# One hybrid layer step: four token mixers, gated feed-forward, final norm

A Trainium2 kernel in raw Bass, and a series of changes to it. Each change is traced through the code, then its result is given.

The kernel streams weight tiles through a ring of four slots: SP loads `raw`, ACT writes the rounded part `wh`, DVE writes the remainder `wl`, and PE multiplies both parts into six PSUM banks, with `raw_landed`, `hi_ready`, `lo_ready` and `tile_used` ordering the four engines. These four walk the same tile numbers, and side work for the norms and the four mixers is hung on chosen tiles. A statistic is folded by DVE, its upper partitions are lifted by ACT, PE takes the mean in one of two spare banks and, except for `d_mean` and `a_mean`, ACT forms a root and DVE polishes it in `inv_root`. Most of the long convolution over the prompt runs on DVE as single steps spread over tiles by `STEPS`, each adding one tap of one block into `T1` behind the counter `conv_done`. The feed-forward part then runs mostly in a device loop, followed by the final norm over two halves of the tokens.

## The inputs

The reference program's inputs, by name, type and shape:

~~~text
x_prompt: float32 [1, 256, 2048]
x_sample: float32 [8, 4, 2048]
state_conv_a: float32 [1, 8, 30, 512]
state_pool: float32 [1, 8, 15, 512]
state_sconv: float32 [1, 8, 2, 512]
norm_mix_g: float32 [1, 2048]
w_in: float32 [1, 2048, 4096]
conv_a_w: float32 [1, 31, 512]
conv_a_b: float32 [1, 512]
ln_a_g: float32 [1, 512]
ln_a_b: float32 [1, 512]
pool_w: float32 [1, 4, 128, 128]
pool_scale: float32 [1, 512]
sconv_w: float32 [1, 3, 512]
sgu_ln_g: float32 [1, 512]
sgu_ln_b: float32 [1, 512]
sgu_w: float32 [1, 4, 128, 128]
sgu_b: float32 [1, 4, 128]
out_norm_g: float32 [1, 2048]
w_out: float32 [1, 2048, 2048]
norm_ffn_g: float32 [1, 2048]
w_gate: float32 [1, 2048, 5632]
w_up: float32 [1, 2048, 5632]
w_down: float32 [1, 5632, 2048]
final_norm_g: float32 [2048]
~~~

## The kernel

This version passes the check below. Parts that the changes do not touch are left out, as marked.

~~~python
from contextlib import ExitStack
import concourse.bass as bass
from concourse import mybir
from concourse.alu_op_type import AluOpType as ALU
ACT = mybir.ActivationFunctionType
F32 = mybir.dt.float32
F32R = mybir.dt.float32r
P = 128
D = 2048
KD = D // P
SEQ = 256
NB, NS = 8, 4
T = SEQ + NB * NS
GRP = 512
NG = GRP // P
F = 5632
NF = F // GRP
CW = 31
PW = 15
SW = 3
EPS = 1e-6
TK = 2
TILE = TK * GRP
RING = 4
BANKS = 6
XQ = 8
AHEAD = RING - 1
HALF_TILES, EARLY = 2, 6
GA, GS = CW - 1 + SEQ, CW - 1 + NS
PA, PS = PW + SEQ, PW + NS
CA, CS = SW - 1 + SEQ, SW - 1 + NS
GL, PL, CL = GA + NB * GS, PA + NB * PS, CA + NB * CS
A_VAL, A_GATE, POOL, C_H, C_B, C_C, D_U, D_V = range(8)
STRIPS = [A_GATE, A_VAL, POOL, D_V, D_U, C_H, C_C, C_B]
MIX_A, MIX_B, MIX_C, MIX_D = range(4)
OUT_GROUPS = [(0, (MIX_B, MIX_D)), (1, (MIX_B, MIX_D, MIX_C)), (2, (MIX_B, MIX_D, MIX_C)), (3, (MIX_B, MIX_D, MIX_C)),
              (0, (MIX_C, MIX_A)), (1, (MIX_A,)), (2, (MIX_A,)), (3, (MIX_A,))]
HALVES = GRP // (TK * P)
OUT_TILES = [(g, strip, m, half) for g, (strip, mixers) in enumerate(OUT_GROUPS) for m in mixers for half in range(HALVES)]
PER = D // (TK * P)
assert len(OUT_TILES) == (D // GRP) * PER
T_IN = 0
T_OUT = T_IN + len(STRIPS) * PER
T_G0 = T_OUT + (D // GRP) * PER
T_U0 = T_G0 + PER
T_LOOP = T_U0 + PER
PER_DN = GRP // (TK * P)
BODY = 2 * PER + (D // GRP) * PER_DN
T_END = T_LOOP + (NF - 1) * BODY
TILES = T_END + (D // GRP) * PER_DN
S_OUT = len(STRIPS)
S_G0 = S_OUT + len(OUT_GROUPS)
S_U0 = S_G0 + 1
S_LOOP = S_U0 + 1
S_BODY = 2 + D // GRP
S_END = S_LOOP + (NF - 1) * S_BODY
S_ALL = S_END + D // GRP
assert XQ == PER
assert S_BODY * NG % BANKS == 0 and BODY % RING == 0
VECS = [("norm_mix_g", KD), ("conv_a_b", NG), ("ln_a_g", NG), ("ln_a_b", NG), ("pool_scale", NG),
        ("sgu_ln_g", NG), ("sgu_ln_b", NG), ("out_norm_g", KD), ("norm_ffn_g", KD), ("final_norm_g", KD),
        ("sconv_w", SW * NG), ("conv_a_w", CW * NG)]
VROW, NV = {}, 0
for _name, _rows in VECS:
    VROW[_name] = NV
    NV += _rows
NORM = {n: i for i, n in enumerate(["s1", "b_rms", "d_var", "d_rms", "c_rms", "a_var", "a_rms", "s2"])}
TAKEN = {n: ("var_used", i + 1) for n, i in NORM.items()}
TAKEN.update({"d_mean": ("d_cent", 1), "a_mean": ("a_cent", 1)})
TAKEN.update({f"b{n}": ("b_out", n + 1) for n in range(NG)})
TAKEN.update({f"vt{n}": ("vt_ready", n + 1) for n in range(2)})
TAKEN.update({f"z{n}": ("z_biased", n + 1) for n in range(NG)})
MISC = ["s1", "b0", "b1", "b2", "b3", "d_mean", "b_rms", "d_var", "vt0", "vt1", "z0", "z1", "z2", "z3",
        "d_rms", "c_rms", "a_mean", "a_var", "a_rms", "s2", "s3a", "s3b"]
STATS = ["s1", "d_mean", "b_rms", "d_var", "d_rms", "c_rms", "a_mean", "a_var", "a_rms", "s2"]
MISC_AT = {name: i for i, name in enumerate(MISC)}
STEPS = {20: 2, 21: 4, 22: 5, 25: 2, 26: 2, 27: 2, 28: 1, 29: 5, 30: 5, 31: 1, 32: 1, 33: 1, 34: 1, 35: 2, 36: 3,
         40: 2, 41: 2, 42: 5, 43: 4, 44: 4, 45: 3, 46: 6, 47: 2, 48: 5, 49: 2, 50: 4, 51: 3, 53: 3, 54: 2, 55: 1,
         56: 2, 57: 1, 58: 2, 59: 2, 60: 5, 61: 4, 62: 3, 64: 3, 66: 5, 69: 3}
assert sum(STEPS.values()) == (CW - 1) * NG - 5
WARM = 9
HT = T // 2
PIECES = [(0, slice(0, 4)), (0, slice(4, 8)), (0, slice(8, 12)), (0, slice(12, 16)),
          (1, slice(0, 4)), (1, slice(4, 8)), (1, slice(8, 12)), (1, slice(12, 14)), (1, slice(14, 16))]
def group_end(g):
    return T_OUT + max(i for i, tile in enumerate(OUT_TILES) if tile[0] == g)
GROUP_AT = {group_end(g): g for g in range(len(OUT_GROUPS))}
Y_AT = {group_end(NG + m) + 1: m for m in range(D // GRP)}
ROOT_AT = {11: "s1", 37: "b_rms", 40: "d_var", 53: "d_rms", 67: "c_rms", 77: "a_var", 84: "a_rms", T_G0 + 5: "s2"}
IN_PAIR = ("b_rms", "c_rms", "a_rms")
LIFT_AT = {8: "s1", 32: "d_mean", 34: "b_rms", 37: "d_var", 50: "d_rms", 65: "c_rms", 70: "a_mean", 74: "a_var", 82: "a_rms", T_G0 + 2: "s2"}
def full_at(strip, n):
    return (NG - 1) * strip + n + 1
def use_of(strip, n):
    return NG * strip + n
def hybrid_step(nc, a, o):
    ctx = ExitStack()
    with ctx:
        def sb(name, cols, dt=F32):
            return ctx.enter_context(nc.sbuf_tensor(name, [P, cols], dt))
        def sem(name):
            return ctx.enter_context(nc.semaphore(name))
        def blocks(t, n=NG):
            return t.rearrange("p (n t) -> p n t", n=n)
        x_sb = sb("x_sb", KD * T)
        xh_sb, xl_sb = sb("xh_sb", KD * T, F32R), sb("xl_sb", KD * T, F32R)
        mh_sb, ml_sb = sb("mh_sb", KD * T, F32R), sb("ml_sb", KD * T, F32R)
        raw = sb("raw", RING * TILE)
        wh, wl = sb("wh", RING * TILE, F32R), sb("wl", RING * TILE, F32R)
        X = blocks(x_sb[:, :], KD)
        XH, XL = blocks(xh_sb[:, :], KD), blocks(xl_sb[:, :], KD)
        MH, ML = blocks(mh_sb[:, :], KD), blocks(ml_sb[:, :], KD)
        NT = NG * T
        work = sb("work", 5 * NT)
        T0, T1, T2 = (blocks(work[:, i * NT:(i + 1) * NT]) for i in range(3))
        t4_sq = work[:, 3 * NT:5 * NT]
        T4, SQ = blocks(t4_sq[:, 0:NT]), blocks(t4_sq[:, NT:2 * NT])
        vt_sb = sb("vt", 3 * GRP)
        vt = vt_sb[:, 0:2 * GRP].rearrange("p (c d) -> p c d", c=2)
        g_sb, p_sb, c_sb = sb("g_sb", NG * GL), sb("p_sb", NG * PL), sb("c_sb", NG * CL)
        G, PP, C = blocks(g_sb[:, :]), blocks(p_sb[:, :]), blocks(c_sb[:, :])
        SG = blocks(g_sb[:, 0:NT])
        PW_H, PW_L = (blocks(t[:, MIX_C * NT:MIX_C * NT + NG * P]) for t in (mh_sb, ml_sb))
        POOL_H, POOL_L = (t[:, MIX_A * NG:MIX_A * NG + NG, :] for t in (MH, ML))
        HU = blocks(p_sb[:, 0:NT])
        pair = sb("pair", 3 * T)
        LEV, LEV2 = blocks(t4_sq[:, 0:NG * PL]), blocks(vt_sb[:, 0:(NG - 1) * PL], NG - 1)
        B_SUM = blocks(pair[:, 0:2 * T], 2)
        WINDOWS = [t[:, 0:NB * NS * CW].rearrange("p (s r k) -> p s r k", s=NB, r=NS) for t in (t4_sq, vt_sb)]
        norm0 = sb("norm0", 3 * T)
        SETS = [[t[:, i * T:(i + 1) * T] for i in range(3)] for t in (norm0, pair)]
# ... lines 132 to 135 left out
        LOW, HIGH = slice(0, P // 2), slice(P // 2, P)
# ... lines 137 to 140 left out
        ZS, LAG = (vt_sb[:, 2 * GRP + i * NG * NB * NS:2 * GRP + (i + 1) * NG * NB * NS].rearrange("p (g s r) -> p g s r", g=NG, s=NB) for i in range(2))
        pw = sb("pw", NG * P)
        LIFTED = {name: pair[:, 2 * T:] if i < 2 else pw[:, 0:T] for i, name in enumerate(STATS)}
        brow = sb("brow", NG * P + NG * NS * NS)
        CORNER = brow[:, NG * P:].rearrange("p (g e) -> p g e", g=NG)
        inv = sb("inv", NG * PW)
        scrap, eps = sb("scrap", 1), sb("eps", 1)
        WT = blocks(wt[:, :])
        PWV, BROW, INV = blocks(pw[:, :]), blocks(brow[:, 0:NG * P]), blocks(inv[:, :])
        def v(name, b):
            return vec[:, VROW[name] + b:VROW[name] + b + 1]
        def tap(k, b):
            return v("conv_a_w", b * CW + k)
        def halves(buf, b, width, first, at, n):
            prompt = buf[:, b, at:at + first]
            sample = buf[:, b, width:].rearrange("p (s r) -> p s r", s=NB)[:, :, at:at + n]
            return prompt, sample
        def g_at(b, k):
            return halves(G, b, GA, SEQ, k, NS)
        def p_at(b, k):
            return halves(PP, b, PA, SEQ, k, NS)
        def c_at(b, k):
            return halves(C, b, CA, SEQ, k, NS)
        def two(t):
            return t[:, 0:SEQ], t[:, SEQ:T].rearrange("p (s r) -> p s r", s=NB)
        def over_blocks(t, n=NG):
            return t.unsqueeze(1).to_broadcast([P, n, T])
        def sample_windows(b):
            g = G[:, b, GA:]
            return bass.AP(g.tensor, g.offset, [g.ap[0], [GS, NB], [1, NS], [1, CW]])
        def sample_taps(b):
            w = vec[:, VROW["conv_a_w"] + b * CW:VROW["conv_a_w"] + b * CW + CW]
            return w.unsqueeze(1).unsqueeze(1).to_broadcast([P, NB, NS, CW])
        def squares_of(q):
            return (T1, T2, T4, SQ)[q // 2][:, q % 2 * TK:q % 2 * TK + TK, :]
        def last_square(b):
            return (T0, HU, SG, SQ)[b // NG][:, b % NG, :]
        GAINED = blocks(work[:, NT:4 * NT], 3 * NG)
        def gained(bs):
            return T0[:, bs.start - 3 * NG:bs.stop - 3 * NG, :] if bs.start >= 3 * NG else GAINED[:, bs, :]
        Y = x_sb[:, :].rearrange("p (h b t) -> p h b t", h=2, b=KD)
        TOKENS = [slice(h * HT, h * HT + HT) for h in range(2)]
        bank = [ctx.enter_context(nc.psum_tensor(f"bank{i}", [P, 512], F32)) for i in range(BANKS + 2)]
# ... lines 184 to 215 left out
        SEMS = {"b_out": b_out, "vt_ready": vt_ready, "var_used": var_used, "d_cent": d_cent, "a_cent": a_cent, "z_biased": z_biased}
        def w_rows(w, row, col):
            return w[row:row + TK * P, col:col + GRP].rearrange("(k p) n -> p k n", k=TK)
        def tile_source(t):
            if t < T_OUT:
                s, kt = divmod(t, PER)
                return w_rows(a["w_in"], kt * TK * P, STRIPS[s] * GRP)
            if t < T_G0:
                _, s, m, half = OUT_TILES[t - T_OUT]
                return w_rows(a["w_out"], m * GRP + half * TK * P, s * GRP)
            if t < T_U0:
                return w_rows(a["w_gate"], (t - T_G0) * TK * P, 0)
            if t < T_LOOP:
                return w_rows(a["w_up"], (t - T_U0) * TK * P, 0)
# ... lines 230 to 237 left out
        def w_down_rows(g, kt):
            return a["w_down"][bass.ds(g * GRP + kt * TK * P, TK * P), :].rearrange("(k p) n -> p k n", k=TK)
        def slot(buf, t):
            return buf[:, (t % RING) * TILE:(t % RING + 1) * TILE]
        class Chain:
            def __init__(self, eng, s):
                self.eng, self.s, self.n = eng, s, 0
            def __call__(self, ins):
                self.n += 1
                ins.then_inc(self.s, 1)
                self.eng.wait_ge(self.s, self.n)
        def misc_bank(name):
            return bank[BANKS + MISC_AT[name] % 2]
# ... lines 251 to 253 left out
            def load(t, src, lo_count, landed_in):
                if lo_count is not None:
                    sp.wait_ge(lo_ready, lo_count)
                sp.dma_start(slot(raw, t).rearrange("p (k n) -> p k n", k=TK), src).then_inc(raw_landed[landed_in], 16)
            def load_half(t, k, landed):
                half = slot(raw, t)[:, k * GRP:(k + 1) * GRP]
                sp.dma_start(half, tile_source(t)[:, k, :]).then_inc(landed, 16)
# ... lines 261 to 298 left out
        def _(pool):
# ... lines 300 to 320 left out
            V = T0[:, :, SEQ:T].rearrange("p g (s r) -> p g s r", s=NB)
            def lag_weights(l):
                return CORNER[:, :, NS * l::NS + 1].unsqueeze(2).to_broadcast([P, NG, NB, NS - l])
# ... lines 324 to 340 left out
        def _(act):
# ... lines 342 to 348 left out
            def hi_at(t):
                if t < TILES:
                    hi(t, 16 * (t // RING + 1), t - RING + 1 if t >= RING else None)
            def square(src, ready, count, prior=None):
                act.wait_ge(ready, count)
                if prior is not None:
                    act.wait_ge(stat_lo, STATS.index(prior) + 1)
                act.activation(SQ, src, ACT.Square).then_inc(squares, 1)
            def root(name):
                _, r, t = SETS[name in IN_PAIR]
                act.wait_ge(misc_full, MISC_AT[name] + 1)
                act.activation(r, misc_bank(name)[:, 0:T], ACT.Abs_reciprocal_sqrt, bias=eps[:, :]).then_inc(root_made, 1)
                act.wait_ge(root_made, NORM[name] + 1)
                act.activation(t, r, ACT.Square, scale=0.5 ** 0.5).then_inc(root_ready, 1)
            def lift(name):
                act.wait_ge(quartered, STATS.index(name) + 1)
                src = B_SUM if name in ("d_mean", "a_mean") else SQ
                act.activation(LIFTED[name][LOW, :], src[HIGH, 0, :], ACT.Copy).then_inc(lifted, 1)
            def mixer_hi(m, src):
# ... lines 368 to 371 left out
            def table(func):
                act.activation(scrap[:, :], ones_d[:, 0:1], func)
            def x_block(b):
                act.activation(XH[:, b, :], X[:, b, :], ACT.Copy, scale=v("norm_mix_g", b)).then_inc(x_hi, 1)
            def x_part(q):
                act.wait_ge(x_landed[q], 16)
                for b in range(q * TK, (q + 1) * TK):
                    x_block(b)
            def hi_half(t, k):
                act.wait_ge(*((first_landed[t], 16) if k == 0 else (raw_landed[t], 16)))
                half = slice(k * GRP, (k + 1) * GRP)
                act.activation(slot(wh, t)[:, half], slot(raw, t)[:, half], ACT.Copy).then_inc(first_hi if k == 0 else hi_ready, 1)
# ... lines 384 to 398 left out
            for t in range(T_LOOP):
# ... lines 400 to 407 left out
                if t == 5:
                    table(ACT.Abs_reciprocal_sqrt)
                if t in ROOT_AT:
                    root(ROOT_AT[t])
                if t == PER - 1:
                    for n in range(NG):
# ... lines 414 to 453 left out
                if t == 36:
                    square(T0, d_cent, 1, "b_rms")
                if t == 38:
                    mixer_hi(MIX_B, T2)
# ... lines 458 to 469 left out
                if t == 49:
                    square(T4, d_out, 2, "d_var")
                if t == 55:
                    mixer_hi(MIX_D, T4)
# ... lines 474 to 480 left out
                if t == 64:
                    square(T2, banks_free, use_of(S_OUT - 1, NG - 1) + 1, "d_rms")
                if t == 69:
                    mixer_hi(MIX_C, T2)
                if t == 73:
                    square(T1, a_cent, 1, "c_rms")
                if t == 78:
                    act.wait_ge(a_stored, 16)
# ... lines 489 to 495 left out
                if t == 81:
                    square(T1, a_out, NG, "a_var")
                if t == 85:
                    mixer_hi(MIX_A, T1)
                if t in Y_AT:
# ... lines 501 to 503 left out
                    if Y_AT[t] == NG - 1:
                        act.wait_ge(mix_lo[MIX_A], HALVES)
                    act.activation((T2, T4, SQ, T1)[Y_AT[t]], X[:, Y_AT[t] * NG:Y_AT[t] * NG + NG, :],
                                   ACT.Square).then_inc(x2_squares, 1)
                if t == T_U0:
# ... lines 509 to 513 left out
            def hidden_hi(count):
                for b in range(NG):
                    act.wait_ge(banks_free, count + b + 1)
                    act.activation(MH[:, b, :], HU[:, b, :], ACT.Copy).then_inc(h_hi, 1)
# ... lines 518 to 528 left out
            def last_squares(bs):
                for b in bs:
                    act.wait_ge(banks_free, use_of(S_END, b) + 1)
                    act.activation(last_square(b), X[:, b, :], ACT.Square).then_inc(last_sq, 1)
            def gain(m):
                for b in range(m * NG, m * NG + NG):
                    act.activation(gained(slice(b, b + 1))[:, 0, :], X[:, b, :], ACT.Copy, scale=v("final_norm_g", b)).then_inc(y_gained, 1)
# ... lines 536 to 546 left out
            for h, name in enumerate(("s3a", "s3b")):
                act.wait_ge(misc_full, MISC_AT[name] + 1)
                act.activation(SETS[0][1][:, TOKENS[h]], misc_bank(name)[:, TOKENS[h]], ACT.Abs_reciprocal_sqrt,
                               bias=eps[:, :]).then_inc(s3_root, 1)
            act.wait_ge(s3_root, 2)
            act.activation(SETS[0][2][:, TOKENS[1]], SETS[0][1][:, TOKENS[1]], ACT.Square, scale=0.5 ** 0.5).then_inc(polished[1], 1)
            act.wait_ge(sums, 1)
            gain(KD // NG - 1)
        @block.vector
        def _(dve):
            chain = Chain(dve, dve_chain)
            steps_done = [NG]
            def lo(t, count):
                dve.wait_ge(hi_ready, count)
                dve.tensor_tensor(slot(wl, t), slot(raw, t), slot(wh, t).bitcast(F32), ALU.subtract).then_inc(lo_ready, 1)
            def lo_at(t):
                if t < TILES:
                    lo(t, t + 1)
# ... lines 565 to 570 left out
            def in_block(strip, n):
                return strip_block(strip, n, (strip + 1) * PER - 1)
            def x_block(b):
                dve.wait_ge(x_hi, b + 1)
                dve.scalar_tensor_tensor(out=XL[:, b, :], in0=X[:, b, :], scalar=v("norm_mix_g", b),
                                         in1=XH[:, b, :].bitcast(F32), op0=ALU.mult, op1=ALU.subtract).then_inc(x_lo, 1)
            def x_part(q):
                for b in range(q * TK, (q + 1) * TK):
                    x_block(b)
            def lo_half(t, k):
                dve.wait_ge(*((first_hi, t + 1) if k == 0 else (hi_ready, t + 1)))
                half = slice(k * GRP, (k + 1) * GRP)
                dve.tensor_tensor(slot(wl, t)[:, half], slot(raw, t)[:, half], slot(wh, t)[:, half].bitcast(F32),
                                  ALU.subtract).then_inc(first_lo if k == 0 else lo_ready, 1)
            def inv_root(name, dst, k_set=0):
                _, r, t = SETS[k_set]
                k = NORM[name]
                dve.wait_ge(root_ready, k + 1)
                dve.scalar_tensor_tensor(out=t, in0=misc_bank(name)[:, 0:T], scalar=-EPS, in1=t, op0=ALU.add,
                                         op1=ALU.mult).then_inc(var_used, 1)
                dve.wait_ge(var_used, k + 1)
                chain(dve.scalar_tensor_tensor(out=dst, in0=t, scalar=1.5, in1=r, op0=ALU.add, op1=ALU.mult))
            def fold(dst, src, i):
                dve.tensor_tensor(dst[:, 0:2, :], src[:, 0:2, :], src[:, 2:4, :], ALU.add).then_inc(halved, 1)
                dve.wait_ge(halved, i)
                dve.tensor_tensor(dst[:, 0, :], dst[:, 0, :], dst[:, 1, :], ALU.add).then_inc(quartered, 1)
            def fold_across(dst, i):
                total, pair_of = dst[LOW, 0, :], stat[i % 2]
                dve.wait_ge(lifted, i)
                dve.tensor_tensor(total, total, LIFTED[STATS[i - 1]][LOW, :], ALU.add).then_inc(summed, 1)
                if i > 2:
                    dve.wait_ge(misc_full, MISC_AT[STATS[i - 3]] + 1)
                dve.wait_ge(summed, i)
                dve.tensor_copy(pair_of[LOW, :], total).then_inc(stat_hi, 1)
                dve.wait_ge(stat_hi, i)
                dve.tensor_tensor(pair_of[HIGH, :], total, pair_of[LOW, :].bitcast(F32), ALU.subtract).then_inc(stat_lo, 1)
            def scale_mixer(m, y, k_set):
                for b in range(NG):
                    dve.scalar_tensor_tensor(out=y[:, b, :], in0=y[:, b, :], scalar=v("out_norm_g", m * NG + b),
                                             in1=SETS[k_set][0], op0=ALU.mult, op1=ALU.mult).then_inc(scaled[m], 1)
            def mixer_lo(m, y):
                for h in range(HALVES):
                    bs, ms = slice(h * TK, h * TK + TK), slice(m * NG + h * TK, m * NG + h * TK + TK)
                    dve.wait_ge(mix_hi[m], h + 1)
                    dve.tensor_tensor(ML[:, ms, :], y[:, bs, :], MH[:, ms, :].bitcast(F32), ALU.subtract).then_inc(mix_lo[m], 1)
            def conv_steps(n):
                for i in range(steps_done[0], steps_done[0] + n):
                    k, b = divmod(i, NG)
                    src, acc = G[:, b, k:k + SEQ], T1[:, b, 0:SEQ]
                    dve.wait_ge(conv_done, i - NG + 1)
                    dve.scalar_tensor_tensor(out=acc, in0=src, scalar=tap(k, b), in1=acc, op0=ALU.mult,
                                             op1=ALU.add).then_inc(conv_done, 1)
                steps_done[0] += n
            def sample_products(b):
                if b >= 2:
                    dve.wait_ge(conv_s_sum, b - 1)
                dve.tensor_tensor(WINDOWS[b % 2], sample_windows(b), sample_taps(b), ALU.mult).then_inc(conv_s_prod, 1)
            def sample_sum(b):
                ys = T1[:, b, SEQ:].rearrange("p (s r) -> p s r", s=NB)
                dve.wait_ge(conv_s_prod, b + 1)
                dve.tensor_reduce(out=ys, in_=WINDOWS[b % 2], axis=mybir.AxisListType.X, op=ALU.add).then_inc(conv_s_sum, 1)
# ... lines 632 to 638 left out
            def pool_sums(dst, src, width):
                start = 2 * width - 1
                dve.tensor_tensor(dst[:, :, start:PL], src[:, :, start:PL], src[:, :, start - width:PL - width],
                                  ALU.add).then_inc(pool_level, 1)
# ... lines 643 to 655 left out
            def residual(b, src):
                dve.tensor_tensor(X[:, b, :], src[:, 0:T], X[:, b, :], ALU.add).then_inc(banks_free, 1)
            def hidden(n, src):
                dve.tensor_tensor(HU[:, n, :], src[:, 0:T], SG[:, n, :], ALU.mult).then_inc(banks_free, 1)
            def hidden_lo(b, count):
                dve.wait_ge(h_hi, count)
                dve.tensor_tensor(ML[:, b, :], HU[:, b, :], MH[:, b, :].bitcast(F32), ALU.subtract).then_inc(h_lo, 1)
# ... lines 663 to 680 left out
            for t in range(T_LOOP):
# ... lines 682 to 710 left out
                if t == 55:
                    for n in range(NG):
                        src, dst, ch = two(in_block(6, n)[:, 0:T]), c_at(n, SW - 1), two(T0[:, n, :])
                        dve.tensor_tensor(dst[0], src[0], ch[0], ALU.mult).then_inc(cin_ready, 1)
                        dve.tensor_tensor(dst[1], src[1], ch[1], ALU.mult).then_inc(banks_free, 1)
                if t == 63:
                    dve.wait_ge(c_scaled, 1)
                    for n in range(NG):
                        src = in_block(7, n)
                        dve.tensor_tensor(T2[:, n, :], src[:, 0:T], T2[:, n, :], ALU.mult).then_inc(banks_free, 1)
                if t == 73:
                    dve.wait_ge(misc_full, MISC_AT["a_mean"] + 1)
                    dve.tensor_tensor(T1, T1, over_blocks(misc_bank("a_mean")[:, 0:T]), ALU.add).then_inc(a_cent, 1)
                if t in GROUP_AT:
                    g = GROUP_AT[t]
                    strip = OUT_GROUPS[g][0]
                    for n in range(NG):
                        if g >= NG:
                            dve.wait_ge(banks_free, use_of(S_OUT + strip, n) + 1)
                        residual(strip * NG + n, strip_block(S_OUT + g, n, t))
                if t == 82:
                    dve.wait_ge(squares, 6)
                    fold(SQ, SQ, 9)
                lo_at(t + AHEAD)
                if t == 82:
                    fold_across(SQ, 9)
                if t in STEPS:
                    conv_steps(STEPS[t])
                if t == 5:
                    dve.wait_ge(x_squares, 4)
                    dve.tensor_tensor(T1, T1, T2, ALU.add).then_inc(x_added, 1)
                if t == 6:
                    dve.wait_ge(x_squares, 8)
                    dve.tensor_tensor(T4, T4, SQ, ALU.add).then_inc(x_added, 1)
                    dve.wait_ge(x_added, 2)
                    dve.tensor_tensor(T1, T1, T4, ALU.add).then_inc(x_added, 1)
                if t == 7:
                    dve.wait_ge(x_added, 3)
                    fold(SQ, T1, 1)
                if t == 8:
                    fold_across(SQ, 1)
                if t == 11:
                    inv_root("s1", s_bc[:, :])
                    chain(dve.tensor_tensor(s2_bc[:, :], s_bc[:, :], s_bc[:, :], ALU.mult))
                    dve.wait_ge(banks_free, use_of(0, NG - 1) + 1)
                    dve.tensor_tensor(T0, T0, over_blocks(s_bc[:, :]), ALU.mult).then_inc(gate_scaled, 1)
                if t == 14:
                    dve.wait_ge(gate_sig, 1)
                    dve.tensor_tensor(T0, T0, over_blocks(s_bc[:, :]), ALU.mult).then_inc(gate_ready, 1)
                if t == 17:
                    dve.wait_ge(banks_free, use_of(1, NG - 1) + 1)
                    sample_products(0)
                    sample_products(1)
                if t in (18, 19):
                    sample_sum(t - 18)
                    sample_products(t - 16)
                if t == 20:
                    sample_sum(2)
                    sample_sum(3)
                if t == 24:
                    dve.wait_ge(banks_free, use_of(2, NG - 1) + 1)
                    pool_sums(LEV, PP, 1)
                if t == 25:
                    dve.wait_ge(pool_level, 1)
                    pool_sums(LEV2, LEV[:, 1:, :], 2)
                if t == 26:
                    dve.wait_ge(pool_level, 2)
                    pool_sums(LEV[:, 2:, :], LEV2[:, 1:, :], 4)
                    dve.wait_ge(pool_level, 3)
                    pool_sums(LEV2[:, 2:, :], LEV[:, 3:, :], 8)
                if t == 27:
                    dve.wait_ge(pool_level, 4)
                    pool_heads()
                    for b in range(NG):
                        pool_mean(b)
                if t == 14:
                    dve.wait_ge(pw_hi, 1)
                    dve.tensor_tensor(PW_L, PWV, PW_H.bitcast(F32), ALU.subtract).then_inc(pw_lo, 1)
                if t == 28:
                    for h in range(HALVES):
                        bs = slice(h * TK, h * TK + TK)
                        dve.wait_ge(pooled_hi, h + 1)
                        dve.tensor_tensor(POOL_L[:, bs, :], T2[:, bs, :], POOL_H[:, bs, :].bitcast(F32), ALU.subtract).then_inc(pooled_lo, 1)
                if t == 32:
                    dve.wait_ge(banks_free, use_of(3, NG - 1) + 1)
                    fold(B_SUM, T0, 2)
                    conv_steps(1)
                    fold_across(B_SUM, 2)
                if t == 34:
                    dve.wait_ge(squares, 1)
                    fold(SQ, SQ, 3)
                    conv_steps(1)
                    fold_across(SQ, 3)
                if t == 35:
                    dve.wait_ge(misc_full, MISC_AT["d_mean"] + 1)
                    dve.tensor_tensor(T0, T0, over_blocks(misc_bank("d_mean")[:, 0:T]), ALU.add).then_inc(d_cent, 1)
                if t == 37:
                    dve.wait_ge(squares, 2)
                    fold(SQ, SQ, 4)
                    conv_steps(1)
                    fold_across(SQ, 4)
                if t == 37:
                    inv_root("b_rms", SETS[1][0], 1)
                    scale_mixer(MIX_B, T2, 1)
                if t == 40:
                    inv_root("d_var", SETS[0][0])
                if t == 41:
                    dve.tensor_tensor(T0, T0, over_blocks(SETS[0][0]), ALU.mult).then_inc(d_unit, 1)
                if t == 41:
                    mixer_lo(MIX_B, T2)
                if t in (46, 48):
                    bs = slice(t - 46, t - 44)
                    dve.wait_ge(mats_landed, 32)
                    for n in range(bs.start, bs.stop):
                        dve.wait_ge(misc_full, MISC_AT[f"z{n}"] + 1)
                        src, dst = (z.rearrange("p (c i) -> p c i", c=2) for z in (misc_bank(f"z{n}")[:, 0:SEQ], T2[:, n, 0:SEQ]))
                        dve.tensor_tensor(dst, src, BROW[:, n, :].unsqueeze(1).to_broadcast([P, 2, P]), ALU.add).then_inc(z_biased, 1)
                    dve.wait_ge(banks_free, use_of(4, bs.stop - 1) + 1)
                    dve.wait_ge(z_biased, bs.stop)
                    dve.wait_ge(zs_ready, 1)
                    dve.tensor_tensor(T4[:, bs, :], T4[:, bs, :], T2[:, bs, :], ALU.mult).then_inc(d_out, 1)
                if t == 50:
                    dve.wait_ge(squares, 3)
                    fold(SQ, SQ, 5)
                    conv_steps(1)
                    fold_across(SQ, 5)
                if t == 53:
                    inv_root("d_rms", SETS[0][0])
                if t == 54:
                    scale_mixer(MIX_D, T4, 0)
                if t == 56:
                    mixer_lo(MIX_D, T4)
                if t == 56:
                    dve.wait_ge(banks_free, use_of(6, NG - 1) + 1)
                if 57 <= t <= 58:
                    short_tap(t - 56)
                if t == 59:
                    dve.wait_ge(short_done, SW * NG)
                    dve.tensor_tensor(T2, T2, over_blocks(s_bc[:, :]), ALU.mult).then_inc(c_scaled, 1)
                if t == 65:
                    dve.wait_ge(squares, 4)
                    fold(SQ, SQ, 6)
                    conv_steps(1)
                    fold_across(SQ, 6)
                if t == 67:
                    inv_root("c_rms", SETS[1][0], 1)
                if t == 68:
                    scale_mixer(MIX_C, T2, 1)
                if t == 70:
                    mixer_lo(MIX_C, T2)
                if t == 70:
                    dve.wait_ge(conv_done, CW * NG)
                    dve.wait_ge(conv_s_bias, NG)
                    fold(B_SUM, T1, 7)
                    fold_across(B_SUM, 7)
                if t == 74:
                    dve.wait_ge(squares, 5)
                    fold(SQ, SQ, 8)
                    fold_across(SQ, 8)
                if t == 77:
                    inv_root("a_var", SETS[0][0])
                    dve.tensor_tensor(T1, T1, over_blocks(SETS[0][0]), ALU.mult).then_inc(a_unit, 1)
                if t == 80:
                    for n in range(NG):
                        dve.wait_ge(a_act, n + 1)
                        dve.tensor_tensor(T1[:, n, :], T1[:, n, :], SG[:, n, :], ALU.mult).then_inc(a_out, 1)
                if t == 84:
                    inv_root("a_rms", SETS[1][0], 1)
                    scale_mixer(MIX_A, T1, 1)
                if t == 86:
                    mixer_lo(MIX_A, T1)
                if t in Y_AT:
                    for b in range(Y_AT[t] * NG, Y_AT[t] * NG + NG):
                        dve.wait_ge(y_hi, b + 1)
                        dve.scalar_tensor_tensor(out=XL[:, b, :], in0=X[:, b, :], scalar=v("norm_ffn_g", b),
                                                 in1=XH[:, b, :].bitcast(F32), op0=ALU.mult,
                                                 op1=ALU.subtract).then_inc(y_lo, 1)
                if t == T_G0 + 1:
                    dve.wait_ge(x2_squares, 2)
                    dve.tensor_tensor(T2, T2, T4, ALU.add).then_inc(x2_added, 1)
                    dve.wait_ge(x2_squares, 4)
                    dve.tensor_tensor(SQ, SQ, T1, ALU.add).then_inc(x2_added, 1)
                if t == T_G0 + 2:
                    dve.wait_ge(x2_added, 2)
                    dve.tensor_tensor(SQ, SQ, T2, ALU.add).then_inc(x2_added, 1)
                    dve.wait_ge(x2_added, 3)
                    fold(SQ, SQ, 10)
                    fold_across(SQ, 10)
                if t == T_G0 + 5:
                    inv_root("s2", s_bc[:, :])
                if t == T_U0 - 1:
                    for n in range(NG):
# ... lines 903 to 949 left out
            for n in range(NG - 1):
                residual(s * NG + n, strip_block(S_END + s, n, t))
                if n == 1:
                    dve.wait_ge(sums, 1)
                    dve.wait_ge(last_sq, KD - NG + 1)
                    dve.tensor_tensor(one_sq, sum_sq, SQ[:, 0, :], ALU.add).then_inc(sums_dve, 1)
                if n == 2:
                    dve.wait_ge(last_sq, KD - NG + 2)
                    dve.wait_ge(sums_dve, 1)
                    dve.tensor_tensor(one_sq, one_sq, SQ[:, 1, :], ALU.add).then_inc(sums_dve, 1)
            src = strip_block(S_END + s, NG - 1, t)
            for h in range(2):
                dve.tensor_tensor(X[:, KD - 1, TOKENS[h]], src[:, TOKENS[h]], X[:, KD - 1, TOKENS[h]], ALU.add).then_inc(banks_free, 1)
            def halved_square():
                dve.wait_ge(s3_root, 1)
                r, t = (SETS[0][i][:, TOKENS[0]] for i in (1, 2))
                dve.scalar_tensor_tensor(out=t, in0=r, scalar=0.5, in1=r, op0=ALU.mult, op1=ALU.mult).then_inc(polished[0], 1)
            def times_var(h):
                dve.wait_ge(polished[h], 1)
                t = SETS[0][2][:, TOKENS[h]]
                dve.scalar_tensor_tensor(out=t, in0=misc_bank(("s3a", "s3b")[h])[:, TOKENS[h]], scalar=-EPS, in1=t,
                                         op0=ALU.add, op1=ALU.mult).then_inc(polished[h], 1)
            def last_root(h):
                dve.wait_ge(polished[h], 2)
                r, t = (SETS[0][i][:, TOKENS[h]] for i in (1, 2))
                dve.scalar_tensor_tensor(out=s_bc[:, TOKENS[h]], in0=t, scalar=1.5, in1=r, op0=ALU.add,
                                         op1=ALU.mult).then_inc(polished[h], 1)
# ... lines 977 to 995 left out
        def _(pe):
# ... lines 997 to 1002 left out
            def mean_of(name, weights=mean_g):
                M = into(name)
                pe.wait_ge(stat_lo, STATS.index(name) + 1)
                pe.matmul(M[:, 0:T], weights[:, :], stat[(STATS.index(name) + 1) % 2][:, :], start=True, stop=True).then_inc(misc_full, 1)
            def turn(name, parts):
                for out, in_ in parts:
                    last = pe.transpose(out, in_, ident[:, :])
                last.then_inc(misc_full, 1)
            def products(t, banks, moving, first, last, free_count, moving_ready=None):
                W_H, W_L = (slot(x, t).rearrange("p (k n) -> p k n", k=TK) for x in (wh, wl))
# ... lines 1013 to 1026 left out
            def strip_banks(strip):
                return [bank[use_of(strip, n) % BANKS] for n in range(NG)]
# ... lines 1029 to 1035 left out
            def by_kind(t, ks, hi_made, lo_made):
                W_H, W_L = (slot(x, t).rearrange("p (k n) -> p k n", k=TK) for x in (wh, wl))
# ... lines 1038 to 1043 left out
                pe.wait_ge(x_lo, last_x)
                for k in ks:
                    for n in range(NG):
                        pe.matmul(bank[n][:, 0:T], W_H[:, k, n * P:(n + 1) * P], XL[:, t * TK + k, :], start=False, stop=False)
                pe.wait_ge(*lo_made)
                for k in ks:
                    for n in range(NG):
                        mm = pe.matmul(bank[n][:, 0:T], W_L[:, k, n * P:(n + 1) * P], XH[:, t * TK + k, :], start=False, stop=False)
                return mm
            for t in range(HALF_TILES):
                by_kind(t, (0,), (first_hi, t + 1), (first_lo, t + 1))
                by_kind(t, (1,), (hi_ready, t + 1), (lo_ready, t + 1)).then_inc(tile_used, 1)
            for t in range(HALF_TILES, EARLY):
                by_kind(t, range(TK), (hi_ready, t + 1), (lo_ready, t + 1)).then_inc(tile_used, 1)
            for t in range(EARLY, T_LOOP):
                if t < T_OUT:
                    s, kt = divmod(t, PER)
                    tile(t, s, kt, PER, XH, XL, kt * TK, (x_lo, kt * TK + TK) if s == 0 else None)
                elif t < T_G0:
                    g, _, m, half = OUT_TILES[t - T_OUT]
                    kt, tiles = t - T_OUT - OUT_TILES.index((g, OUT_GROUPS[g][0], OUT_GROUPS[g][1][0], 0)), len(OUT_GROUPS[g][1]) * HALVES
                    tile(t, S_OUT + g, kt, tiles, MH, ML, m * NG + half * TK, (mix_lo[m], half + 1))
                else:
                    s, kt = divmod(t - T_G0, PER)
                    tile(t, S_G0 + s, kt, PER, XH, XL, kt * TK, (y_lo, kt * TK + TK) if s == 0 else None)
                if t == 10:
                    pe.wait_ge(const_ready, 5)
                    mean_of("s1", mean_d)
                if 29 <= t <= 30:
                    for b in (0, 1) if t == 29 else (2, 3):
                        M = into(f"b{b}")
                        if b == 0:
                            pe.wait_ge(pw_lo, 1)
                        pe.wait_ge(pooled_lo, b // TK + 1)
                        pe.matmul(M[:, 0:T], PW_H[:, b, :], POOL_H[:, b, :], start=True, stop=False)
                        pe.matmul(M[:, 0:T], PW_H[:, b, :], POOL_L[:, b, :], start=False, stop=False)
                        pe.matmul(M[:, 0:T], PW_L[:, b, :], POOL_H[:, b, :], start=False, stop=True).then_inc(misc_full, 1)
                if t == 34:
                    mean_of("d_mean")
                if t == 36:
                    mean_of("b_rms")
                if t == 39:
                    mean_of("d_var")
                if t == 43:
                    pe.wait_ge(vn_ready, NG)
                    for c in range(2):
                        M = into(f"vt{c}")
                        turn(f"vt{c}", [(M[:, b * P:(b + 1) * P], T0[:, b, c * P:(c + 1) * P]) for b in range(NG)])
                if t in (45, 47):
                    pe.wait_ge(vt_ready, 2)
                    pe.wait_ge(masked, 1)
                    for b in (0, 1) if t == 45 else (2, 3):
                        M, cols = into(f"z{b}"), slice(b * P, (b + 1) * P)
                        for c in range(2):
                            mm = pe.matmul(M[:, c * P:(c + 1) * P], vt[:, c, cols], WT[:, b, :], start=True, stop=True)
                        mm.then_inc(misc_full, 1)
                if t == 52:
                    mean_of("d_rms")
                if t == 66:
                    mean_of("c_rms")
                if t == 72:
                    mean_of("a_mean")
                if t == 76:
                    mean_of("a_var")
                if t == 83:
                    mean_of("a_rms")
                if t == T_G0 + 4:
                    mean_of("s2", mean_d)
            with pe.Fori(0, NF - 1) as g:
                for j in range(BODY):
                    t = T_LOOP + j
                    down = PER <= j < BODY - PER
                    if down:
                        i, kt = (j - PER) // PER_DN + 1, (j - PER) % PER_DN
                        tiles, xh, xl, base = PER_DN, MH, ML, kt * TK
                    else:
                        i, kt = (0, j) if j < PER else (S_BODY - 1, j - (BODY - PER))
                        tiles, xh, xl, base = PER, XH, XL, kt * TK
                    pe.wait_ge(lo_ready, g * BODY + (t + 1))
# ... lines 1123 to 1128 left out
            for h, name in enumerate(("s3a", "s3b")):
# ... lines 1130 to 1132 left out
                pe.wait_ge(last_sq, KD - 1)
                pe.matmul(M[:, ts], ones_d[:, :], SQ[:, NG - 2, ts], start=False, stop=False)
                pe.wait_ge(last_sq, KD + h)
                pe.matmul(M[:, ts], ones_d[:, :], SQ[:, NG - 1, ts], start=False, stop=True).then_inc(misc_full, 1)
def kernel(**inputs):
    import numpy as np
# ... lines 1139 to 1145 left out
    def history(name, width, new):
        h = np.asarray(inputs[name])[0].reshape(NB, width, NG, P).transpose(3, 2, 0, 1)
        return np.pad(h, ((0, 0), (0, 0), (0, 0), (0, new))).reshape(P, NG, NB * (width + new))
# ... lines 1149 to 1165 left out
    for name, x in host.items():
        x = np.ascontiguousarray(x)
        arrays[f"in_{name}"] = x
        ins[name] = nc.dram_tensor(f"in_{name}", x.shape, mybir.dt.from_np(x.dtype), kind="ExternalInput").ap()
    outs = {n: nc.dram_tensor(f"out_{n}", s, F32, kind="ExternalOutput").ap() for n, s in shapes.items()}
# ... lines 1171 to 1174 left out
        def last(r):
            r = r[..., -kept:]
            return np.ascontiguousarray(r.transpose(2, 3, 1, 0).reshape(1, -1, kept, GRP))
# ... lines 1178 to 1183 left out
~~~

## The check

Each version is built for the chip and then run in the instruction-level simulator with its race detector on. The run must end, and the outputs must be finite and agree with the reference within bounds. A version can fail by a data race (a PSUM bank conflict among them), a semaphore race, a deadlock, NaN or inf, wrong values, a read of memory that it has not written, or a refusal by the build. The simulator fills memory that was never written with NaN and refuses most reads of bytes that still belong to an earlier tile.

## Change 1, to the kernel above

~~~diff
--- before.py
+++ after.py
@@ -86,7 +86,7 @@
     return T_OUT + max(i for i, tile in enumerate(OUT_TILES) if tile[0] == g)
 GROUP_AT = {group_end(g): g for g in range(len(OUT_GROUPS))}
 Y_AT = {group_end(NG + m) + 1: m for m in range(D // GRP)}
-ROOT_AT = {11: "s1", 37: "b_rms", 40: "d_var", 53: "d_rms", 67: "c_rms", 77: "a_var", 84: "a_rms", T_G0 + 5: "s2"}
+ROOT_AT = {11: "s1", 36: "b_rms", 40: "d_var", 53: "d_rms", 67: "c_rms", 77: "a_var", 84: "a_rms", T_G0 + 5: "s2"}
 IN_PAIR = ("b_rms", "c_rms", "a_rms")
 LIFT_AT = {8: "s1", 32: "d_mean", 34: "b_rms", 37: "d_var", 50: "d_rms", 65: "c_rms", 70: "a_mean", 74: "a_var", 82: "a_rms", T_G0 + 2: "s2"}
 def full_at(strip, n):
@@ -804,13 +804,14 @@
                 if t == 35:
                     dve.wait_ge(misc_full, MISC_AT["d_mean"] + 1)
                     dve.tensor_tensor(T0, T0, over_blocks(misc_bank("d_mean")[:, 0:T]), ALU.add).then_inc(d_cent, 1)
+                if t == 36:
+                    inv_root("b_rms", SETS[1][0], 1)
                 if t == 37:
                     dve.wait_ge(squares, 2)
                     fold(SQ, SQ, 4)
                     conv_steps(1)
                     fold_across(SQ, 4)
                 if t == 37:
-                    inv_root("b_rms", SETS[1][0], 1)
                     scale_mixer(MIX_B, T2, 1)
                 if t == 40:
                     inv_root("d_var", SETS[0][0])
@@ -1080,7 +1081,7 @@
                         pe.matmul(M[:, 0:T], PW_L[:, b, :], POOL_H[:, b, :], start=False, stop=True).then_inc(misc_full, 1)
                 if t == 34:
                     mean_of("d_mean")
-                if t == 36:
+                if t == 35:
                     mean_of("b_rms")
                 if t == 39:
                     mean_of("d_var")
~~~

The change issues `mean_of("b_rms")`, its `root` and its `inv_root` one tile earlier each, at 35 on PE and 36 on ACT and DVE, leaving `scale_mixer(MIX_B, T2, 1)` at 37. Two things are to be checked: whether every wait on `misc_full`, `root_ready` and `var_used` is satisfiable in the new orders, and whether `B_SUM` and `LIFTED["d_mean"]` are finished with before `SETS[1]` is written.

`misc_full` rises in `MISC` order, where `d_mean` is entry 5 and `b_rms` entry 6. PE issues the first at tile 34 and the second at 35, so the order stands. `mean_of("b_rms")` waits for `stat_lo` 3, given by DVE's `fold_across(SQ, 3)` at tile 34, and fills `bank[6]`, while `d_mean` is read from `bank[7]`. ACT's `root("b_rms")` at 36 waits for `misc_full` 7 and raises `root_ready` to 2. DVE's `inv_root` at 36 waits for that 2, and its own first instruction brings `var_used` to 2. The sources lie at DVE 34, PE 35 and ACT 36, none behind a wait it feeds.

`B_SUM` is `pair[:, 0:2 * T]` and `LIFTED["d_mean"]` is `pair[:, 2 * T:]`, together the three parts of `SETS[1]`. `fold_across(B_SUM, 2)` at tile 32 finishes with both at its subtract, which raises `stat_lo` to 2. `root` writes `SETS[1]` only after `misc_full` 7, hence after `stat_lo` 3, which counts that subtract. `inv_root` writes later still, and its `chain` wait completes `SETS[1][0]` before `scale_mixer` at 37.

Verdict: it passes the check.

Result: the version passed the check.

## Change 2, on top of change 1

~~~diff
--- before.py
+++ after.py
@@ -75,8 +75,8 @@
 STATS = ["s1", "d_mean", "b_rms", "d_var", "d_rms", "c_rms", "a_mean", "a_var", "a_rms", "s2"]
 MISC_AT = {name: i for i, name in enumerate(MISC)}
 STEPS = {20: 2, 21: 4, 22: 5, 25: 2, 26: 2, 27: 2, 28: 1, 29: 5, 30: 5, 31: 1, 32: 1, 33: 1, 34: 1, 35: 2, 36: 3,
-         40: 2, 41: 2, 42: 5, 43: 4, 44: 4, 45: 3, 46: 6, 47: 2, 48: 5, 49: 2, 50: 4, 51: 3, 53: 3, 54: 2, 55: 1,
-         56: 2, 57: 1, 58: 2, 59: 2, 60: 5, 61: 4, 62: 3, 64: 3, 66: 5, 69: 3}
+         38: 1, 40: 2, 41: 2, 42: 5, 43: 4, 44: 4, 45: 3, 46: 6, 47: 2, 48: 5, 49: 2, 50: 4, 51: 2, 53: 3, 54: 2,
+         55: 1, 56: 2, 57: 1, 58: 2, 59: 2, 60: 5, 61: 4, 62: 3, 64: 3, 66: 5, 69: 3}
 assert sum(STEPS.values()) == (CW - 1) * NG - 5
 WARM = 9
 HT = T // 2
~~~

The change moves one convolution step in `STEPS` from tile 51 to tile 38, so the steps between those tiles each run one place sooner. Two things are to be checked: whether `steps_done` and `conv_done` still reach `CW * NG` before the wait at tile 70, and whether each moved step finds its `G` input and `T1` accumulator ready and unused by others.

`STEPS` still sums to 115, and the `conv_steps(1)` calls at tiles 32, 34, 37, 50 and 65 add 5. `steps_done` starts at 4 and ends at 124, which is `CW * NG`, with the last entry at tile 69. All entries are positive, so each step from 4 to 123 is issued once and raises `conv_done` once, before the wait at tile 70. The index is 44 after tile 37. Tile 38 takes step 44, the index stays one ahead through tile 50, and tile 51 with two steps ends at 87 as it did with three.

Step `i` waits for `conv_done` at `i - 3`, the count of step `i - 4`, which is the previous tap of the same block. Step 44, tap 11 of block 0, waits for 41, given by step 40. `T1` is columns 1152 to 2303 of `work`; the other printed work of tiles 38 to 51 uses `T0`, `T2`, `T4` and `SQ`, which are disjoint from it. For `G`, DVE waited at tile 17 for `banks_free` 8, all four blocks of the `A_VAL` strip. Running sooner only widens the distance to the reuse of `g_sb` as `SG`.

Verdict: it passes the check.

Result: the version passed the check.

## Change 3, on top of change 2

~~~diff
--- before.py
+++ after.py
@@ -86,7 +86,7 @@
     return T_OUT + max(i for i, tile in enumerate(OUT_TILES) if tile[0] == g)
 GROUP_AT = {group_end(g): g for g in range(len(OUT_GROUPS))}
 Y_AT = {group_end(NG + m) + 1: m for m in range(D // GRP)}
-ROOT_AT = {11: "s1", 36: "b_rms", 40: "d_var", 53: "d_rms", 67: "c_rms", 77: "a_var", 84: "a_rms", T_G0 + 5: "s2"}
+ROOT_AT = {11: "s1", 37: "b_rms", 40: "d_var", 53: "d_rms", 67: "c_rms", 77: "a_var", 84: "a_rms", T_G0 + 5: "s2"}
 IN_PAIR = ("b_rms", "c_rms", "a_rms")
 LIFT_AT = {8: "s1", 32: "d_mean", 34: "b_rms", 37: "d_var", 50: "d_rms", 65: "c_rms", 70: "a_mean", 74: "a_var", 82: "a_rms", T_G0 + 2: "s2"}
 def full_at(strip, n):
@@ -747,14 +747,12 @@
                 if t == 7:
                     dve.wait_ge(x_added, 3)
                     fold(SQ, T1, 1)
-                if t == 8:
-                    fold_across(SQ, 1)
-                if t == 11:
+                if t == 10:
                     inv_root("s1", s_bc[:, :])
                     chain(dve.tensor_tensor(s2_bc[:, :], s_bc[:, :], s_bc[:, :], ALU.mult))
                     dve.wait_ge(banks_free, use_of(0, NG - 1) + 1)
                     dve.tensor_tensor(T0, T0, over_blocks(s_bc[:, :]), ALU.mult).then_inc(gate_scaled, 1)
-                if t == 14:
+                if t == 13:
                     dve.wait_ge(gate_sig, 1)
                     dve.tensor_tensor(T0, T0, over_blocks(s_bc[:, :]), ALU.mult).then_inc(gate_ready, 1)
                 if t == 17:
@@ -794,8 +792,6 @@
                 if t == 32:
                     dve.wait_ge(banks_free, use_of(3, NG - 1) + 1)
                     fold(B_SUM, T0, 2)
-                    conv_steps(1)
-                    fold_across(B_SUM, 2)
                 if t == 34:
                     dve.wait_ge(squares, 1)
                     fold(SQ, SQ, 3)
@@ -804,14 +800,13 @@
                 if t == 35:
                     dve.wait_ge(misc_full, MISC_AT["d_mean"] + 1)
                     dve.tensor_tensor(T0, T0, over_blocks(misc_bank("d_mean")[:, 0:T]), ALU.add).then_inc(d_cent, 1)
-                if t == 36:
-                    inv_root("b_rms", SETS[1][0], 1)
                 if t == 37:
                     dve.wait_ge(squares, 2)
                     fold(SQ, SQ, 4)
                     conv_steps(1)
                     fold_across(SQ, 4)
                 if t == 37:
+                    inv_root("b_rms", SETS[1][0], 1)
                     scale_mixer(MIX_B, T2, 1)
                 if t == 40:
                     inv_root("d_var", SETS[0][0])
@@ -1081,7 +1076,7 @@
                         pe.matmul(M[:, 0:T], PW_L[:, b, :], POOL_H[:, b, :], start=False, stop=True).then_inc(misc_full, 1)
                 if t == 34:
                     mean_of("d_mean")
-                if t == 35:
+                if t == 36:
                     mean_of("b_rms")
                 if t == 39:
                     mean_of("d_var")
~~~

The change moves the `b_rms` work back one tile, moves the `s1` and gate work on DVE one tile earlier, and removes `fold_across(SQ, 1)`, `fold_across(B_SUM, 2)` and one `conv_steps(1)`. Two things are to be checked: whether `summed`, `stat_hi` and `stat_lo` reach the counts that later waits name, and whether `conv_done` reaches `CW * NG` by tile 70.

Each `fold_across` call raises `summed`, `stat_hi` and `stat_lo` by one. With the calls for 1 and 2 gone, the next one in DVE's program is `fold_across(SQ, 3)` at tile 34. At tile 10 DVE enters `inv_root("s1", s_bc[:, :])` and waits for `root_ready` 1. ACT raises that only in `root("s1")`, behind `misc_full` 1. PE raises `misc_full` to 1 only in `mean_of("s1", mean_d)`, behind `stat_lo` 1. `stat_lo` stands at 0, and its next increment sits at tile 34 on DVE, behind the wait at tile 10. DVE waits for ACT, ACT for PE and PE for DVE, so the circle is closed. DVE has made its last `lo` for tile 13, and the weight stream stops with it.

`conv_steps` is now called for 115 steps through `STEPS` and four more singly, 119 in all, taking the index from 4 to 123. The wait at tile 70 names 124 and would not be met. `fold_across(SQ, 3)` would also wait for `summed` 3 after one increment. Both faults lie beyond tile 10 and are never reached: the kernel deadlocks first.

Verdict: it deadlocks.

Result: the version deadlocked.

~~~text
DeadlockException: Deadlock detected!
simulate(): machine quiescent with 52 timeline(s) still parked — deadlock:
  core 0 I-103: parked on SemWait { wait: SyncWait { sync_type: semaphore, id: 122, ant_name: Some("lo_ready"), wait_mode: sem_ge_imm, wait_value: Some(15), wait_reg: None }, receive_overhead_ns: 0 }
  core 0 I-1515: parked on SemWait { wait: SyncWait { sync_type: semaphore, id: 143, ant_name: Some("root_ready"), wait_mode: sem_ge_imm, wait_value: Some(1), wait_reg: None }, receive_overhead_ns: 7 }
  core 0 I-1517: parked on DeviceAcquire { device: Engine { engine: DVE, component: WAIT_STAGE }, role: OTHER, parts: DeviceParts { mask: 65535, mode: 0 } }
  core 0 I-1519: parked on DeviceAcquire { device: Engine { engine: DVE, component: WAIT_STAGE }, role: OTHER, parts: DeviceParts { mask: 65535, mode: 0 } }
[cut]
~~~

## Change 4, on top of change 2

~~~diff
--- before.py
+++ after.py
@@ -86,7 +86,7 @@
     return T_OUT + max(i for i, tile in enumerate(OUT_TILES) if tile[0] == g)
 GROUP_AT = {group_end(g): g for g in range(len(OUT_GROUPS))}
 Y_AT = {group_end(NG + m) + 1: m for m in range(D // GRP)}
-ROOT_AT = {11: "s1", 36: "b_rms", 40: "d_var", 53: "d_rms", 67: "c_rms", 77: "a_var", 84: "a_rms", T_G0 + 5: "s2"}
+ROOT_AT = {11: "s1", 37: "b_rms", 40: "d_var", 53: "d_rms", 67: "c_rms", 77: "a_var", 84: "a_rms", T_G0 + 5: "s2"}
 IN_PAIR = ("b_rms", "c_rms", "a_rms")
 LIFT_AT = {8: "s1", 32: "d_mean", 34: "b_rms", 37: "d_var", 50: "d_rms", 65: "c_rms", 70: "a_mean", 74: "a_var", 82: "a_rms", T_G0 + 2: "s2"}
 def full_at(strip, n):
@@ -804,14 +804,13 @@
                 if t == 35:
                     dve.wait_ge(misc_full, MISC_AT["d_mean"] + 1)
                     dve.tensor_tensor(T0, T0, over_blocks(misc_bank("d_mean")[:, 0:T]), ALU.add).then_inc(d_cent, 1)
-                if t == 36:
-                    inv_root("b_rms", SETS[1][0], 1)
                 if t == 37:
                     dve.wait_ge(squares, 2)
                     fold(SQ, SQ, 4)
                     conv_steps(1)
                     fold_across(SQ, 4)
                 if t == 37:
+                    inv_root("b_rms", SETS[1][0], 1)
                     scale_mixer(MIX_B, T2, 1)
                 if t == 40:
                     inv_root("d_var", SETS[0][0])
@@ -1081,7 +1080,7 @@
                         pe.matmul(M[:, 0:T], PW_L[:, b, :], POOL_H[:, b, :], start=False, stop=True).then_inc(misc_full, 1)
                 if t == 34:
                     mean_of("d_mean")
-                if t == 35:
+                if t == 36:
                     mean_of("b_rms")
                 if t == 39:
                     mean_of("d_var")
~~~

The change puts `mean_of("b_rms")` back at tile 36 and its `root` and `inv_root` back at tile 37, keeping the convolution step at tile 38. Two things are to be checked: whether the waits among `fold_across(SQ, 4)`, `lift("d_var")` and `root("b_rms")` at tile 37 can all be met, and whether `inv_root` completes `SETS[1][0]` before `scale_mixer(MIX_B, T2, 1)` reads it.

`root("b_rms")` waits for `misc_full` 7 and `lift("d_var")` for `quartered` 4, both on ACT at tile 37. PE gives 7 at tile 36, needing `stat_lo` 3 from DVE's `fold_across(SQ, 3)` at 34. DVE gives `quartered` 4 in `fold(SQ, SQ, 4)` at 37, needing `squares` 2 from ACT's `square(T0, d_cent, 1, "b_rms")` at 36. `fold_across(SQ, 4)` then waits for `lifted` 4 and for `misc_full` 6, which PE gave at 34. Only after it does DVE wait in `inv_root` for `root_ready` 2. Neither ACT job needs anything that DVE issues after `fold(SQ, SQ, 4)`, so in either order no circle closes.

`inv_root` waits for `var_used` 2, its own first instruction, before its last instruction writes `SETS[1][0]`. That one is wrapped in `chain`, which raises `dve_chain` and waits for the new count, so the write is complete before `scale_mixer(MIX_B, T2, 1)` is issued. `B_SUM`, which shares `pair`, was finished with at `stat_lo` 2, inside the 3 that PE waited for. The step at tile 38 is step 44; it uses `G` and `T1`, not `pair`, and waits for `conv_done` 41 from step 40 at tile 36.

Verdict: it passes the check.

Result: the version passed the check.
